# A change to a kernel

A Trainium2 kernel in raw Bass. Each change is traced through the code before it is run; then its result is given, and at the end why.

## The inputs

From the reference program:

~~~python
D_MODEL = 1024
BATCH = 1
SEQ = 256
DEPTH = 2
CHUNK = 64
Q_BLOCK = 128
EPS = 1e-6
A_HEADS = 8
A_HEAD_DIM = 64
A_WIDTH = A_HEADS * A_HEAD_DIM
KV_LATENT = 128
IDX_HEADS = 8
IDX_DIM = 64
TOPK_MAX = 256
B_WIDTH = D_MODEL - A_WIDTH
B_GROUPS = 4
B_GROUP_DIM = B_WIDTH // B_GROUPS
SGU_CHUNK = 128
POOL_WINDOWS = (2, 4, 8, 16)
C_GROUPS = len(POOL_WINDOWS)
C_GROUP_DIM = D_MODEL // C_GROUPS
N_GROUPS = 4
EXPERTS_PER_GROUP = 8
N_EXPERTS = N_GROUPS * EXPERTS_PER_GROUP
TOP_K_IN_GROUP = 2
D_EXPERT = 256
IN_SIZES = (A_WIDTH, KV_LATENT, IDX_HEADS * IDX_DIM, IDX_DIM, IDX_HEADS, B_WIDTH, B_WIDTH)
D_IN = sum(IN_SIZES)
IN_OFFSETS = tuple(int(o) for o in np.cumsum(IN_SIZES)[:-1])
N_EVEN = (DEPTH + 1) // 2
N_ODD = DEPTH // 2
kernel_name = "hybrid_dsa_sgu_pool_hmoe_trunk"
_drawn_inputs = setup_inputs
def setup_inputs(seed: int = 0) -> dict:
    key = jax.random.key(seed)
    ks = iter(jax.random.split(key, 32))
    f32 = jnp.float32
    D = D_MODEL
    def nrm(shape, scale):
        return jax.random.normal(next(ks), shape, f32) * scale
    def gain(shape):
        return 1.0 + 0.02 * jax.random.normal(next(ks), shape, f32)
    return {
        "x": nrm((BATCH, SEQ, D), 1.0),
        "c": nrm((BATCH, D), 1.0),
        "w_mod": nrm((DEPTH, D, 6 * D), 0.5 * D ** -0.5),
        "b_mod": nrm((DEPTH, 6 * D), 0.02),
        "norm_mix": gain((DEPTH, D)),
        "norm_ffn": gain((DEPTH, D)),
        "w_in": nrm((N_EVEN, D, D_IN), D ** -0.5),
        "kv_norm": gain((N_EVEN, KV_LATENT)),
        "w_kv_up": nrm((N_EVEN, KV_LATENT, 2 * A_HEAD_DIM), KV_LATENT ** -0.5),
        "sgu_norm": gain((N_EVEN, B_WIDTH)),
        "w_s": nrm((N_EVEN, B_GROUPS, SGU_CHUNK, SGU_CHUNK), SGU_CHUNK ** -0.5),
        "b_s": gain((N_EVEN, B_GROUPS, SGU_CHUNK)),
        "w_o": nrm((N_EVEN, D, D), D ** -0.5),
        "w_pool": nrm((N_ODD, C_GROUPS, C_GROUP_DIM, C_GROUP_DIM), C_GROUP_DIM ** -0.5),
        "pool_scale": gain((N_ODD, D)),
        "w_gr": nrm((DEPTH, D, N_GROUPS), D ** -0.5),
        "b_gr": nrm((DEPTH, N_GROUPS), 0.01),
        "w_er": nrm((DEPTH, D, N_EXPERTS), D ** -0.5),
        "b_er": nrm((DEPTH, N_EXPERTS), 0.01),
        "w_gate": nrm((DEPTH, N_EXPERTS, D, D_EXPERT), D ** -0.5),
        "w_up": nrm((DEPTH, N_EXPERTS, D, D_EXPERT), D ** -0.5),
        "w_down": nrm((DEPTH, N_EXPERTS, D_EXPERT, D), D_EXPERT ** -0.5),
        "norm_out": gain((D,)),
    }
def setup_inputs(seed=0):
    import zlib
    import numpy as np
    out = dict(_drawn_inputs(seed))
    spreads = {}
    factors = {'norm_mix': 3.066,
     'norm_ffn': 4.151,
     'kv_norm': 8.0,
     'sgu_norm': 8.0,
     'b_s': 7.337,
     'pool_scale': 5.902,
     'b_gr': 5.43,
     'b_er': 6.461,
     'norm_out': 2.812}
    for name, (base, spread) in spreads.items():
        noise = np.random.default_rng([zlib.crc32(name.encode()), seed]).standard_normal(out[name].shape)
        drawn = base * np.exp(spread * noise) if base else spread * noise
        out[name] = __import__('jax').numpy.asarray(drawn.astype(out[name].dtype))
    for name, factor in factors.items():
        out[name] = (out[name] * factor).astype(out[name].dtype)
    return out
~~~

## The kernel

This version passes the check below. Parts that the changes do not touch are left out, as marked.

~~~python
from contextlib import ExitStack
import concourse.bass as bass
from concourse import mybir
F32 = mybir.dt.float32
F32R = mybir.dt.float32r
I32 = mybir.dt.int32
ALU = mybir.AluOpType
ACT = mybir.ActivationFunctionType
AX = mybir.AxisListType.X
P = 128
EPS = 1e-6
CHUNK = 64
# ... lines 13 to 16 left out
def trunk(nc, x, c, w_mod, b_mod, norm_mix, norm_ffn, w_in, kv_norm, w_kv_up, sgu_norm, w_s, b_s, w_o,
          w_pool, pool_scale, w_gr, b_gr, w_er, b_er, w_gate, w_up, w_down, norm_out, out):
    T, D = x.shape[1:]
    L, NE, _, FE = w_gate.shape
    NG = w_gr.shape[2]
    EG = NE // NG
    TT, KT, FT = T // P, D // P, FE // P
    H, HD = 8, 64
    LAT = kv_norm.shape[1]
    HALF = 512
    SLOTS = 2 * T
    WIN = 64
    PASSES = T // WIN
    PADDED = SLOTS + WIN
# ... lines 31 to 33 left out
    RCOLS = EG + NE
    assert (T, D, L, NE, FE, NG, LAT, BW) == (256, 1024, 2, 32, 256, 4, 128, 512)
    with ExitStack() as ctx:
# ... lines 37 to 40 left out
        CH = 4
        XS = 4
        EDGE, REACH = 16, P + 16
        ring = sb("ring", [P, CH * KT * HALF])
        dn_w = sb("dn_w", [P, 2, FT, D])
        with nc.sbuf_tensor("early_w", [P, KT * HALF], F32) as early_w:
            pass
        xn_parts = sb("xn_parts", [P, 2, TT, D], F32R)
        sel = sb("sel", [P, TT, SLOTS], F32R)
        x_res = sb("x_res", [P, TT, D])
        xn = sb("xn", [P, TT, D])
        hT = sb("hT", [P, KT, T])
        gates = sb("gates", [P, 4, D])
# ... lines 54 to 56 left out
        before = sb("before", [P, P])
        slot_no = sb("slot_no", [P, SLOTS])
        rows = sb("rows", [P, D])
        wroute_room = sb("wroute", [P, L * KT * RCOLS + HD - RCOLS])
        join = sb("join", [P, RCOLS])
        broute = sb("broute", [P, L, RCOLS])
# ... lines 63 to 68 left out
        ab = sb("ab", [P, L, 4, KT])
        cs = sb("cs", [P, 3, KT])
# ... lines 71 to 82 left out
        win_i = sb("win_i", [1, PASSES * NE + 2], I32)
        eid_i = sb("eid_i", [1, PASSES * NE], I32)
        grp_i = sb("grp_i", [1, L], I32)
        ring_w = ring[:, :].rearrange("p (s w m) -> p s w m", s=CH, w=2)
        ring_k = ring[:, :].rearrange("p (s w k f) -> p s w k f", s=CH, w=2, k=KT)
        wroute = wroute_room[:, 0:L * KT * RCOLS].rearrange("p (l k n) -> p l k n", l=L, k=KT)
# ... lines 89 to 104 left out
        ws_raw = ar(3072, 512, g=4)
        score, keep, dist = ar(8192, 512, t=2), ar(8704, 512, t=2), ar(9216, 512, t=2)
        bsb, wsT = ar(9728, 512, g=4), ar(10240, 512, g=4)
        kiT, kT, v2 = ar(10752, 256), ar(11008, 256), ar(11264, 256, t=2)
        xnf = xn[:, :, :].rearrange("p a b -> p (a b)")
        catT = xnf.rearrange("p (k t) -> p k t", k=8)
# ... lines 111 to 116 stand in the diff
        th, gl = hflat[:, 0:FE], hflat[:, FE:2 * FE]
        act_s = hflat[:, 1024:1280].rearrange("p (t f) -> p t f", t=FT)
        actT = [v.rearrange("p (t s) -> p t s", t=FT) for v in (hflat[:, 1280:1536], ar(6656, 256))]
        raw_lg = (stage[:, 1, :], stage[:, 0, :])
        gate_a, gate_b, hot = hflat[:, 512:768], hflat[:, 768:1024], hflat[:, 1536:1792]
        pos_now, slot_gate = hflat[:, 1792:1793], hflat[:, 1793:1795]
# ... lines 123 to 127 left out
        asg1, asg2, asg, tot = v3(270, NE), v3(334, NE), v3(398, NE), rt[:, 526:526 + P]
        bank = [ctx.enter_context(nc.psum_tensor(f"bank{i}", [P, 512], F32)) for i in range(8)]
        mods = [(l, v) for l in range(L) for v in range(6)]
        def halves(vec):
            return [("mod", 2 * mods.index(vec) + part) for part in range(2)]
# ... lines 133 to 135 left out
        ATT, EARLY_W, ARENA_A, ARENA_B = CH, CH + 1, CH + 2, CH + 3
        second_down = [(xn[:, :, :], gates[:, 2 - l:4 - l, :]) for l in range(L)]
        last_down = [[v.rearrange("p t d -> p (t d)").rearrange("p (e t m) -> p e t m", e=2, t=FT) for v in rooms] for rooms in second_down]
        front = [(("mod", 0), 0), (("mod", 1), 1), (("mod", 2), 2), (("mod", 3), 3), (("in", "kv"), ATT), (("in", "qi"), EARLY_W),
                 (m2a, 0), (m2b, 1), (n0a, 2), (("in", "q"), ATT), (("in", "v"), 3), (n0b, 0), (("in", "u"), 1),
                 (("out", 0), EARLY_W), (m4a, 2), (m4b, 0), (("out", 1), 3), (m3a, 2), (m3b, 0), (m5a, 1), (n4b, 2), (m5b, ATT),
                 (n1a, ARENA_A), (n1b, ARENA_B), (n4a, ATT)]
        middle = [(m, slot) for m, slot in zip(halves((1, 2)) + halves((1, 3)) + halves((1, 5)), (0, 1, 3, 2, 0, 1))]
        plan, slots = zip(*front, *middle)
        FIRST = len(front)
        PAIRS = (((0, 2), (1, 3)), ((2, 3), (0, 1)))
        place = {key: n for n, key in enumerate(plan)}
        by_dve = [m2a, m2b, m4b, m3a, m3b, n4b, m5a, m5b]
        by_pe = [("mod", 0), ("mod", 1), ("mod", 2), ("mod", 3), ("in", "kv"), ("in", "qi"), n0a, ("in", "q"), n0b, ("in", "v"), m4a, ("in", "u"),
# ... lines 150 to 156 stand in the diff
            past = [plan[i] for i in range(n) if slot_of(i) == slot_of(n)]
            if not past:
                return
            key = past[-1]
            if key in by_dve:
                eng.wait_ge(S["dve_used"], by_dve.index(key) + 1)
            else:
                eng.wait_ge(S["chunk_done"], chunk_no[key] + 1)
        def slot_at(n):
            where = slot_of(n)
            if where in (ARENA_A, ARENA_B):
                return ar((where - ARENA_A) * KT * HALF, KT * HALF)
            return scratch if where == ATT else early_w if where == EARLY_W else ring[:, where * KT * HALF:(where + 1) * KT * HALF]
        def chunk_at(n):
            return slot_at(n).rearrange("p (k n) -> p k n", k=KT)
        def mod_at(n):
            return slot_at(n).rearrange("p (k n) -> p k n", k=KT // 2)
        def arrivals(n):
            return 16 * sum(chunk_dmas[i] for i in range(n + 1) if slot_of(i) == slot_of(n))
# ... lines 176 to 186 left out
        vec_sum[0, 4], vec_sum[0, 3], vec_sum[1, 4] = gates[:, 3, :], gates[:, 2, :], ar(8192, D)
# ... lines 188 to 201 left out
            columns_past = [v for v in past if v not in GATE and (vec in GATE or banks_of(v) == banks_of(vec))]
            if columns_past and columns.index(columns_past[-1]) < 2:
                eng.wait_ge(S["col_turned"], columns.index(columns_past[-1]) + 1)
            elif columns_past:
                eng.wait_ge(S["col_kept"], columns.index(columns_past[-1]) - 1)
        names = """c_in x_in early_in small_in late_in fold_done consts c_tanh csb_ready
            chunk_done bias_kept dve_used reduced xn_part1 xn_part2 wpool_in mod_split gate_done mod_kept col_turned col_kept ab_ready
            square_sum mean_sq inv_rms xn_ready xT_done hT_act hT_dve x_half x_ready
            ws_turned wsT_copied gain_row gain_ready
            qi_done qi_kept kv_sq kv_ms kv_inv wkv_ready kv_ready kt_turned kiT_ready kvnT_ready
            kup_done kup_kept q_done q_kept v_done v_kept v_poly v_tanh ln_ms ln_inv vln_ready
            u_done u_kept u_poly u_tanh u_ready score_done score_relu score_added
            att_done att_shift att_exp att_ready p_turned pT_ready pv_done cat_act ln_bias
            mix_done sgu_done sgu_kept bT_ready
            lg_done g_shift e_group e_pair_in e_pair asg_ready tot_done tot_ready off_done
            slot_ready sel_ready rows_turned rows_act rows_dve xg_done xg_act xg_dve xw_half win_ready
            row_done row_kept band_ready x_scaled out_dve out_stored scale_ready dve_own pool_own""".split()
        S = {n: sem(n) for n in names}
        chunk_in = [sem(f"chunk_in{i}") for i in range(CH + 4)]
        second_in = (chunk_in[EARLY_W], chunk_in[ATT])
        second_past = (arrivals(place["out", 0]), arrivals(place[n4a]))
        gate_in = [[sem(f"gate_in{l}_{i}") for i in range(2)] for l in range(L)]
        up_in = [[sem(f"up_in{l}_{i}") for i in range(2)] for l in range(L)]
        dn_in = [sem(f"dn_in{l}") for l in range(L)]
        last_in = [(second_in[l], up_in[l][0]) for l in range(L)]
        E = [{n: sem(f"{n}{l}") for n in ("xw_ready", "gate_done", "unit_done", "gu_tanh", "gl_ready", "act_ready", "act_turned",
                                          "actT_ready", "down_done", "y_kept", "y_hi", "y_lo", "places_step", "sel_kept",
                                          "slot_gate", "comb_done")} for l in range(L)]
        POOLED = (2, 3, 6, 7)
        def gather_bank(k):
            return bank[1 if k == 4 else 2 + k % 4]
        def head_at(place):
            return 2 * (place % (H // 2)) + place // (H // 2)
# ... lines 235 to 237 left out
            return PAIRS[l][b]
        def of_pair(view, l, b):
            first, second = pair_slots(l, b)
            return view[:, first:second + 1:second - first]
        EARLY, SMALL, LATE = 5, 3, 5 + 4 * L
# ... lines 243 to 251 stand in the diff
                dst, arrived = chunk_at(n), chunk_in[slot_of(n)]
# ... lines 253 to 260 stand in the diff
                elif what == "kv":
                    sp.dma_start(dst[:, :, 0:LAT], win_in[:, :, KV0:KV0 + LAT]).then_inc(arrived, 16)
                    sp.dma_start(dst[:, :, LAT:LAT + 72], win_in[:, :, KI0:KI0 + 72]).then_inc(arrived, 16)
                else:
                    a = {"qi": QI0, "q": Q0, "v": V0, "u": U0}[what]
                    sp.dma_start(dst, win_in[:, :, a:a + HALF]).then_inc(arrived, 16)
# ... lines 267 to 279 left out
            for n in range(FIRST - 1):
                slot_freed(sp, n)
                if slot_of(n) in (ARENA_A, ARENA_B) or plan[n] == m5b:
# ... lines 283 to 286 left out
            def expert_at(j):
                return sp.value_load(eid_i[0:1, bass.ds(j, 1)], min_val=0, max_val=NE - 2)
            for l in range(L):
                if l == 0:
                    sp.wait_ge(S["dve_used"], by_dve.index(n4b) + 1)
                else:
                    sp.wait_ge(S["mix_done"], 10)
                    down(l, 0)
                    sp.wait_ge(S["chunk_done"], chunk_no["mod", 19] + 1)
                gate_load(l, 0, 0)
                up_load(l, 0, 0)
                if l == 0:
                    slot_freed(sp, place[n4a])
                    chunk(place[n4a])
                    sp.wait_ge(S["dve_used"], by_dve.index(m5a) + 1)
                    sp.wait_ge(S["chunk_done"], chunk_no["out", 1] + 1)
                else:
                    sp.wait_ge(S["chunk_done"], chunk_no["mod", 23] + 1)
# ... lines 305 to 313 left out
                groups = sp.value_load(grp_i[0:1, l:l + 1], min_val=0, max_val=(PASSES - 1) * NE // XS) + NE // XS
# ... lines 315 to 337 left out
                for half in range(2):
                    for e in range(2):
                        sp.dma_start(last_down[l][half][:, e], w_down[l, NE - 2 + e].rearrange("(p t) d -> p t d", t=FT)[:, :, half * HALF:(half + 1) * HALF]
                                     ).then_inc(last_in[l][half], 16)
                if l == 0:
                    for n in range(FIRST, len(plan)):
                        if n >= FIRST + CH:
                            slot_freed(sp, n)
                        else:
                            sp.wait_ge(E[l]["unit_done"], groups * 2 - (slot_of(n) in pair_slots(l, 0)))
# ... lines 348 to 356 left out
        def _(pool):
            own = 0
            def done(ins):
                nonlocal own
                own += 1
                ins.then_inc(S["pool_own"], 1)
                pool.wait_ge(S["pool_own"], own)
            done(pool.memset(ident[:], 0.0))
            done(pool.affine_select(out=ident[:], in_=ident[:], compare_op=ALU.not_equal, fill=1.0, base=0,
                                    pattern=[[-1, P]], channel_multiplier=1))
# ... lines 367 to 378 left out
            pool.dma_start(rows[1:13], b_mod.rearrange("l (v d) -> (l v) d", v=6)).then_inc(S["early_in"], 16)
            for dst, src in ((rows[0:P:32], pool_scale[0].partition_broadcast(4)),
                             (rows[OUT_ROW:OUT_ROW + 1], norm_out.rearrange("(o d) -> o d", o=1)),
                             (rows[GAIN_ROW:GAIN_ROW + 1], norm_mix[1:2])):
                pool.dma_start(dst, src).then_inc(S["early_in"], 16)
            power(0)
# ... lines 385 to 394 stand in the diff
            pool.tensor_scalar(keep, dist, -1.0, 0.0, ALU.mult, ALU.max)
            done(pool.tensor_scalar(dist, dist, 0.0, None, ALU.max))
            done(pool.tensor_tensor(dist, dist, keep, ALU.add))
            done(pool.memset(wsT[CHUNK:P, :, 0:CHUNK], 0.0))
            done(pool.iota(rank[:], [[-1, 8]], base=8, channel_multiplier=0, allow_small_or_imprecise_dtypes=True))
            done(pool.iota(lane[:], [[0, 1]], base=0, channel_multiplier=1, allow_small_or_imprecise_dtypes=True))
            done(pool.tensor_scalar(lane[WIN:P, :], lane[WIN:P, :], -float(WIN), None, ALU.add))
# ... lines 402 to 408 stand in the diff
                pool.dma_start(dst, src, allow_slow_non_contiguous=True).then_inc(S["small_in"], 16)
            pool.wait_ge(S["kv_ms"], 1)
            pool.tensor_tensor(stat[:, 10:12], stat[:, 8:10], mhalf[:], ALU.pow).then_inc(S["kv_inv"], 1)
            pool.wait_ge(S["chunk_done"], chunk_no["in", "q"] + 1)
            for dst, src in ((sgug[:], sgu_norm[0].rearrange("(g p) -> p g", p=P)),
                             (bsb[:, 0:2], b_s[0, 0:2].partition_broadcast(P)),
                             (bsb[:, 2:4], b_s[0, 2:4].partition_broadcast(P)),
                             (gain_col[:, 1], norm_ffn[0].rearrange("(p k) -> p k", k=KT)),
# ... lines 417 to 424 stand in the diff
            pool.wait_ge(S["ln_ms"], 1)
            pool.tensor_tensor(stat[:, 18:20], stat[:, 16:18], mhalf[:], ALU.pow).then_inc(S["ln_inv"], 1)
            inner, first = band[:, :, 0:EDGE], band[:, :, EDGE:EDGE + REACH]
            done(pool.memset(first, 1.0))
            for g in range(4):
                win = 2 ** (g + 1)
                done(pool.affine_select(out=first[:, g, :], in_=first[:, g, :], compare_op=ALU.is_ge, fill=0.0, base=0,
                                        pattern=[[1, REACH]], channel_multiplier=-1))
                done(pool.affine_select(out=first[:, g, :], in_=first[:, g, :], compare_op=ALU.is_ge, fill=0.0, base=win - 1,
                                        pattern=[[-1, REACH]], channel_multiplier=1))
                done(pool.tensor_scalar(inner[:, g, :], first[:, g, 0:EDGE], 1.0 / win, None, ALU.mult))
                for j in range(win - 1):
                    pool.tensor_scalar(first[:, g, j:j + 1], first[:, g, j:j + 1], 1.0 / (j + 1), None, ALU.mult)
# ... lines 438 to 443 stand in the diff
            power(3)
            for t in range(TT):
                pool.wait_ge(S["mean_sq"], 5 + t)
                pool.tensor_tensor(stat[:, 4 + t:5 + t], stat[:, 2 + t:3 + t], mhalf[:, 0:1], ALU.pow).then_inc(S["inv_rms"], 1)
        @block.tensor
        def _(pe):
            def arrived(key):
                n = place[key]
                pe.wait_ge(chunk_in[slot_of(n)], arrivals(n))
                return chunk_at(n)
            def turned(src, t, k, natural):
                return src[:, t, k * P:(k + 1) * P] if natural else src[:, t, :].rearrange("p (q k) -> p k q", k=KT)[:, k]
            def by_quadrant(v, q, natural):
                return v.rearrange("p (k q i) -> p q k i", q=4, i=32)[:, q] if natural else v[:, q * KT * 32:(q + 1) * KT * 32]
            def quadrant(vec, q):
                to = bank[banks_of(vec)[0]][32 * q:32 * q + 32, 0:KT * 32]
                return to.rearrange("p (k i) -> p k i", k=KT) if vec in NATURAL else to
# ... lines 461 to 467 stand in the diff
                    last = part == 1
                    r = ident[:, BIAS_ROW[vec]:BIAS_ROW[vec] + 1].to_broadcast([P, 32])
                    if vec in GATE:
                        for half in range(2):
                            at = slice(half * HALF, (half + 1) * HALF)
                            for q in range(4):
                                k = part * 4 + q
                                ins = pe.matmul(bank[half][32 * q:32 * q + 32, :], cs[:, 2, k:k + 1].to_broadcast([P, 32]),
                                                w[:, q, at], start=not last, stop=last)
                            for q in range(0 if last else 4):
                                part_at = slice(half * HALF + q * P, half * HALF + (q + 1) * P)
                                ins = pe.matmul(bank[half][32 * q:32 * q + 32, q * P:(q + 1) * P], r, rows[:, part_at],
                                                start=False, stop=False)
                    else:
# ... lines 482 to 487 stand in the diff
                        if not last and vec not in late_bias:
                            if vec == turns[0]:
                                pe.wait_ge(S["early_in"], 16 * EARLY)
                            for q in range(4):
                                ins = pe.matmul(quadrant(vec, q), r, by_quadrant(rows[:, :], q, natural), start=False, stop=False)
# ... lines 493 to 506 left out
            def gate(vec, half):
                at = slice(half * HALF, (half + 1) * HALF)
                pe.wait_ge(S["mod_split"], 2 * split.index(vec) + half + 1)
                pe.matmul(bank[half][:, :], pick4[:].to_broadcast([P, P]), gates[:, GATE[vec], at], start=True, stop=True
                          ).then_inc(S["gate_done"], 1)
            def turn(n, natural=False):
                pe.wait_ge(S["xn_ready"], n // 2 + 1)
                for kk in range(4):
                    for k in (2 * kk, 2 * kk + 1):
                        for t in range(TT):
                            a = (k % 2) * T + t * P
                            ins = pe.transpose(bank[2 + kk][:, a:a + P], turned(xn, t, k, natural), ident[:])
                    ins.then_inc(S["xT_done"], 1)
            def pooled():
                pe.wait_ge(S["band_ready"], 1)
                pe.wait_ge(S["xn_ready"], 2)
                for kk in range(4):
                    inner, first = band[:, kk, 0:EDGE], band[:, kk, EDGE:EDGE + REACH]
                    for k in (2 * kk, 2 * kk + 1):
                        a, b = (k % 2) * T, POOLED[kk]
# ... lines 527 to 530 left out
            def turn_raw(l, tiles=range(TT)):
                for t in tiles:
                    pe.wait_ge(S["x_ready"], 2 * TT * l + t + 1)
                    for kk in range(4):
                        for k in (2 * kk, 2 * kk + 1):
                            a = (k % 2) * T + t * P
                            ins = pe.transpose(bank[2 + kk][:, a:a + P], turned(x_res, t, k, False), ident[:])
# ... lines 538 to 549 left out
            def by_channel(key, banks, first_done, before_second):
                w = arrived(key)
                for m in range(4):
# ... lines 553 to 557 left out
                    if m == 1:
                        ins.then_inc(first_done, 1)
                        if key == ("in", "qi"):
# ... lines 561 to 574 left out
            ins.then_inc(S["gain_row"], 1)
# ... lines 576 to 578 left out
            w = arrived(("in", "kv"))
# ... lines 580 to 586 left out
            by_channel(("in", "qi"), (6, 7), S["qi_done"], (S["gain_ready"], 1))
# ... lines 588 to 607 left out
            ins.then_inc(S["ws_turned"], 1)
# ... lines 609 to 617 left out
            pe.wait_ge(S["wsT_copied"], 1)
# ... lines 619 to 630 left out
            def project_v(t):
                w = arrived(("in", "v"))
# ... lines 633 to 636 left out
            def project_u(i):
                w = arrived(("in", "u"))
# ... lines 639 to 644 left out
            def turn_p(v):
# ... lines 646 to 652 left out
                for i in range(4):
                    src = att0[:, places[i], :] if v < 2 else att1[:, places[i % 2], (i // 2) * P:(i // 2 + 1) * P]
                    ins = pe.transpose(b[:, i * P:(i + 1) * P], src, ident[:])
# ... lines 656 to 693 left out
            for half in range(2):
                w = arrived(("out", half))
                for part, t in ((0, 0), (0, 1), (1, 0), (1, 1)) if half == 0 else ((0, 0), (1, 0), (0, 1), (1, 1)):
                    if half == 0 and (part, t) == (1, 0):
                        pe.wait_ge(S["bT_ready"], 1)
                    if half == 1 and (part, t) == (0, 0):
                        reduce((0, 3))
                    for k in range(4 * part, 4 * part + 4):
                        ins = pe.matmul(bank[(3, 4, 6, 7)[2 * half + t]][:, :], catT[:, k, t * P:(t + 1) * P], w[:, k, :],
                                        start=(k == 0), stop=(k == KT - 1))
                    if part == 1:
# ... lines 705 to 708 left out
            def rows_of(pair, b):
                for r, v in enumerate(pair):
                    for t in range(TT):
                        ins = pe.matmul(bank[b][:, r * T + t * P:r * T + (t + 1) * P], v[:, t:t + 1].to_broadcast([P, P]), ident[:],
                                        start=True, stop=True)
# ... lines 714 to 720 stand in the diff
                                        start=(k == 0), stop=(k == KT - 1))
                        if k == KT - 1:
                            ins.then_inc(S["fold_done"], 1)
                def raw_logits():
                    for n, k in enumerate(by_arrival):
                        hT_ready(2 * l + 2, k)
                        at = (l * KT + k) * RCOLS
                        ins = pe.matmul(bank[6][HD * (n % 2):HD * (n % 2) + HD, 0:T], wroute_room[:, at:at + HD], hT[:, k, :],
                                        start=(n < 2), stop=(n >= KT - 2))
                    ins.then_inc(S["lg_done"], 1)
                def join_halves():
                    pe.wait_ge(S["xn_part1"], 3 * l + 2)
                    for t in range(TT):
                        ins = pe.matmul(bank[6][:, T + t * 64:T + t * 64 + RCOLS], raw_lg[l][:, t * P:(t + 1) * P], join[:], start=True, stop=True)
# ... lines 735 to 747 left out
                pe.matmul(bank[6][0:NE, P:2 * P], a0, ones[:], start=True, stop=False)
                pe.matmul(bank[6][0:NE, P:2 * P], a1, ones[:], start=False, stop=True).then_inc(S["tot_done"], 1)
                pe.matmul(b[:, 0:NE], before[:], a0, start=True, stop=False)
                pe.matmul(b[:, NE:2 * NE], ones[:], a0, start=False, stop=False)
                pe.matmul(b[:, NE:2 * NE], before[:], a1, start=False, stop=False)
                pe.wait_ge(S["tot_ready"], l + 1)
                pe.matmul(b[:, 0:2 * NE].rearrange("p (r e) -> p r e", r=2), tot[0:NE, :],
                          before[0:NE, 0:NE].unsqueeze(1).to_broadcast([NE, 2, NE]), start=False, stop=True).then_inc(S["off_done"], 1)
                pe.matmul(bank[6][:, 0:NE], tot[0:NE, :], before[0:NE, 0:NE], start=True, stop=True)
                pe.matmul(bank[6][:, NE:2 * NE], ones[:], a0, start=True, stop=False)
                pe.matmul(bank[6][:, NE:2 * NE], ones[:], a1, start=False, stop=True).then_inc(S["off_done"], 1)
# ... lines 759 to 765 left out
                def gathered(k, t):
                    for part in range(2):
                        ins = pe.matmul(gather_bank(k)[:, :], turned(xn_parts[:, part], t, k, False), sel[:, t, :],
                                        start=(t == 0 and part == 0), stop=(t == TT - 1 and part == 1))
# ... lines 770 to 784 left out
            def experts(l):
# ... lines 786 to 839 left out
                def combine(p, b, last=False):
# ... lines 841 to 844 left out
                    for n in range(2):
                        pe.wait_ge(e["y_lo"], p * 2 + (n + 1))
                        for t in range(TT):
                            for part in range(2):
                                ins = pe.matmul(bank[4 + 2 * n + t][:, :], sel[:, b, t * P:(t + 1) * P],
                                                xn_parts[:, part, b, n * HALF:(n + 1) * HALF],
                                                start=(isinstance(p, int) and p == 0 and part == 0), stop=(last and part == 1))
# ... lines 852 to 882 left out
                groups = pe.value_load(grp_i[0:1, l:l + 1], min_val=0, max_val=(PASSES - 1) * NE // XS) + NE // XS
# ... lines 884 to 910 left out
        def _(act):
            def parts(vec):
                act.wait_ge(S["chunk_done"], chunk_no["mod", 2 * mods.index(vec) + 1] + 1)
# ... lines 914 to 919 left out
            def keep_column(vec):
                if vec in reduced:
                    act.wait_ge(S["reduced"], reduced.index(vec) + 1)
                else:
                    act.wait_ge(S["chunk_done"], chunk_no["mod", 2 * mods.index(vec) + 1] + 1)
                act.copy(blocks(stage_of(vec), vec), by_block(bank[banks_of(vec)[0]][:, 0:KT * 32], vec)).then_inc(S["col_kept"], 1)
            def squares(n):
                for half in range(2):
                    for t in range(TT):
# ... lines 929 to 932 left out
                        at = slice(half * HALF, (half + 1) * HALF)
                        act.activation(ar((9216 if n else 0) + t * D + half * HALF, HALF), x_res[:, t, at], ACT.Square,
                                       accum_out=stat[:, 20 + 2 * half + t:21 + 2 * half + t]).then_inc(S["square_sum"], 1)
            def modulated(n, l, which, dst, shifted=True):
# ... lines 937 to 940 left out
                for k in range(4):
                    act.wait_ge(S["xT_done"], 4 * n + k // 2 + 1)
                    src, a = bank[(POOLED[k // 2] if n == 2 else 2 + k // 2)][:, (k % 2) * T:(k % 2 + 1) * T], ab[:, l, which, k:k + 1]
                    if shifted:
                        ins = act.activation(dst[:, k, :], src, ACT.Identity, scale=a, bias=ab[:, l, which + 1, k:k + 1])
                    else:
                        ins = act.activation(dst[:, k, :], src, ACT.Identity, scale=a)
                    ins.then_inc(S["hT_act"], 1)
            act.wait_ge(S["c_in"], 16)
            act.activation(cs[:, 1, :], cs[:, 0, :], ACT.Tanh, scale=0.5).then_inc(S["c_tanh"], 1)
# ... lines 951 to 957 left out
            act.wait_ge(S["chunk_done"], chunk_no["in", "kv"] + 1)
# ... lines 959 to 966 left out
            for i, ready in enumerate((S["qi_done"], None)):
                if ready is not None:
                    act.wait_ge(ready, 1)
                else:
                    act.wait_ge(S["chunk_done"], chunk_no["in", "qi"] + 1)
                act.copy(flat(qiT[:, 2 * i:2 * i + 2, :]), bank[6 + i][:, :]).then_inc(S["qi_kept"], 1)
            act.wait_ge(S["ws_turned"], 1)
# ... lines 974 to 976 left out
            act.copy(wsT[CHUNK:P, :, CHUNK:P], turned_ws[CHUNK:P, :, CHUNK:P]).then_inc(S["wsT_copied"], 1)
# ... lines 978 to 1023 left out
            def keep_heads(t):
                act.wait_ge(S["pv_done"], 2 * t + 2)
                for b in range(2):
                    at = slice(b * HD, (b + 1) * HD)
                    act.copy(catT[at, 0:4, t * P:(t + 1) * P], bank[3 + b][at, :].rearrange("p (k q) -> p k q", k=4)
# ... lines 1029 to 1068 left out
            def experts(l):
                e = E[l]
                def window(p, b):
                    for h in range(2):
                        start = act.value_load(win_i[0:1, bass.ds(p * 2 + h, 1)], min_val=0, max_val=SLOTS)
# ... lines 1074 to 1085 left out
                def high_y(p, b):
                    if not isinstance(p, int) or p >= 2:
                        act.wait_ge(e["comb_done"], p - 1)
                    for n in range(2):
                        at = slice(n * HALF, (n + 1) * HALF)
                        act.wait_ge(e["y_kept"], p * 2 + (n + 1))
                        act.copy(xn_parts[:, 0, b, at], y_s[:, b, at]).then_inc(e["y_hi"], 1)
# ... lines 1093 to 1108 left out
                def gathered(k):
                    act.wait_ge(S["xg_done"], KT * l + k + 1)
                    act.activation(xgT[:, k, 0:SLOTS], gather_bank(k)[:, :], ACT.Identity,
                                   scale=ab[:, l, 2, k:k + 1], bias=ab[:, l, 3, k:k + 1]).then_inc(S["xg_act"], 1)
                for part, ready in enumerate((S["xw_half"], e["xw_ready"])):
                    at = slice(4 * part, 4 * part + 4)
                    gathered(4 * part), gathered(4 * part + 2)
                    if part == 0:
                        act.wait_ge(S["win_ready"], l + 1)
                        starts = [act.value_load(win_i[0:1, h:h + 1], min_val=0, max_val=SLOTS) for h in range(2)]
                    act.wait_ge(S["xg_act"], 4 * l + 2 * part + 2)
                    act.wait_ge(S["xg_dve"], 4 * l + 2 * part + 2)
                    for h in range(2):
                        ins = act.copy(xw[:, 0, h, at], xgT[:, at, bass.ds(starts[h], WIN)])
                    ins.then_inc(ready, 1)
                groups = act.value_load(grp_i[0:1, l:l + 1], min_val=0, max_val=(PASSES - 1) * NE // XS) + NE // XS
# ... lines 1125 to 1141 left out
        def _(dve):
            own = 0
            def done(ins):
                nonlocal own
                own += 1
                ins.then_inc(S["dve_own"], 1)
                dve.wait_ge(S["dve_own"], own)
            tt, ts, stt = dve.tensor_tensor, dve.tensor_scalar, dve.scalar_tensor_tensor
            def mean_square(n):
                dve.wait_ge(S["square_sum"], 2 * TT * n + TT)
                done(ts(stat[:, 0:2], stat[:, 20:22], 1.0 / D, EPS, ALU.mult, ALU.add))
                dve.wait_ge(S["square_sum"], 2 * TT * n + 2 * TT)
                stt(stat[:, 2:4], stat[:, 22:24], 1.0 / D, stat[:, 0:2], ALU.mult, ALU.add).then_inc(S["mean_sq"], 1)
# ... lines 1155 to 1172 left out
            def shift_column(l, which):
                column = turned_column((l, which // 2 * 3), 0)
                if (l, which) == (1, 0):
                    dve.wait_ge(S["band_ready"], 1)
# ... lines 1177 to 1196 left out
            def modulated(n, l, which, dst, shifted=True):
                for k in range(4, KT):
                    dve.wait_ge(S["xT_done"], 4 * n + k // 2 + 1)
                    src, a = bank[(POOLED[k // 2] if n == 2 else 2 + k // 2)][:, (k % 2) * T:(k % 2 + 1) * T], ab[:, l, which, k:k + 1]
                    if shifted:
                        ins = ts(dst[:, k, :], src, a, ab[:, l, which + 1, k:k + 1], ALU.mult, ALU.add)
                    else:
                        ins = ts(dst[:, k, :], src, a, None, ALU.mult)
                    ins.then_inc(S["hT_dve"], 1)
            def accumulate(vec, part, steps=range(KT // 2)):
                acc, r = vec_sum[vec], BIAS_ROW[vec]
                key = halves(vec)[part]
                if part == 0 and vec == (0, 2):
                    done(ts(acc, rows[:, :], ident[:, r:r + 1], None, ALU.mult))
                elif part == 0:
                    dve.wait_ge(S["bias_kept"], ((0, 3), (0, 5)).index(vec) + 1)
                dve.wait_ge(chunk_in[slot_of(place[key])], arrivals(place[key]))
                for kk in steps:
                    k = part * (KT // 2) + kk
                    w = mod_at(place[key])[:, kk, :]
                    if kk == 0 and part == 1 and halves(vec)[0] in by_pe:
                        ins = ts(acc, w, cs[:, 2, k:k + 1], None, ALU.mult)
                    else:
                        ins = stt(acc, w, cs[:, 2, k:k + 1], acc, ALU.mult, ALU.add)
                    if kk < KT // 2 - 1:
                        done(ins)
                    else:
                        ins.then_inc(S["dve_used"], 1)
                        dve.wait_ge(S["dve_used"], by_dve.index(key) + 1)
            def residual(gate, n, b, tmp, ready, value):
                t, at = n % 2, slice(n // 2 * HALF, (n // 2 + 1) * HALF)
                dve.wait_ge(ready, value)
                y = tmp[:, t * HALF:(t + 1) * HALF]
                done(tt(y, bank[b][:, :], gates[:, gate, at], ALU.mult))
                ins = tt(x_res[:, t, at], x_res[:, t, at], y, ALU.add)
# ... lines 1232 to 1235 left out
            done(stt(cs[:, 1, :], cs[:, 1, :], 1.0, cs[:, 0, :], ALU.add, ALU.mult))
            ts(cs[:, 2, :], cs[:, 1, :], 0.5, None, ALU.mult).then_inc(S["csb_ready"], 1)
# ... lines 1238 to 1240 left out
            dve.wait_ge(S["gain_row"], 1)
# ... lines 1242 to 1245 left out
            dve.tensor_copy(gain_col[:, 3, :], spread.rearrange("p (k i) -> p k i", k=KT)[:, :, 0]).then_inc(S["gain_ready"], 1)
# ... lines 1247 to 1336 left out
            dve.wait_ge(S["late_in"], 16 * LATE)
            dve.wait_ge(S["sgu_done"], 1)
            for g in range(4):
                src = bank[3 + g // 2][:, (g % 2) * T:(g % 2 + 1) * T].rearrange("p (n i) -> p n i", n=2)
                ins = stt(catT[:, 4 + g, :].rearrange("p (n i) -> p n i", n=2), src, sgug[:, g:g + 1],
# ... lines 1342 to 1361 left out
            def first_max(oh, src, mx, eq):
                n = src.shape[1]
                top = rt_m[:, 0:n]
                done(dve.tensor_reduce(mx, src, AX, ALU.max))
                done(tt(eq, src, mx.unsqueeze(2).to_broadcast([P, n, EG]), ALU.is_equal))
                done(tt(eq, eq, rank[:].unsqueeze(1).to_broadcast([P, n, EG]), ALU.mult))
                done(dve.tensor_reduce(top, eq, AX, ALU.max))
                done(tt(oh, eq, top.unsqueeze(2).to_broadcast([P, n, EG]), ALU.is_equal))
            def route(l):
# ... lines 1371 to 1382 left out
                done(tt(shift_lg, bank[(0, 7)[l]][:, 0:RCOLS], shift_lg, ALU.add))
                low_parts(0)
                dve.wait_ge(S["lg_done"], 2 * l + 2)
                lg = v3(0, RCOLS)
                for t in range(TT):
                    ins = stt(lg[:, t, :], bank[6][:, T + t * 64:T + t * 64 + RCOLS], stat[:, 4 + t:5 + t], shift_lg, ALU.mult, ALU.add)
                done(ins)
                G1 = NG + 1
                def by_group(a, n):
                    return rt[:, a:a + TT * n * EG].rearrange("p (t g e) -> p t g e", t=TT, g=n)
                def rows8(a, n):
                    return rt[:, a:a + TT * n * EG].rearrange("p (r e) -> p r e", e=EG)
                pg, top1, top2, lead = rt[:, 108:110], rt[:, 80:80 + TT * G1], rt[:, 668:668 + TT * NG], v3(676, NG)
                first_max(rows8(176, G1), rows8(0, G1), top1, rows8(462, G1))
                oh1, oh2, e2 = by_group(176, G1), by_group(552, NG), by_group(112, NG)
                ohg, oh1 = oh1[:, :, 0, 0:NG], oh1[:, :, 1:G1]
                done(stt(e2, oh1, FAR, by_group(0, G1)[:, :, 1:G1], ALU.mult, ALU.add))
                first_max(rows8(552, NG), rows8(112, NG), top2, rows8(462, NG))
                chosen = ohg.unsqueeze(3).to_broadcast([P, TT, NG, EG])
                per_group = [a.rearrange("p t (g e) -> p t g e", g=NG) for a in (asg, asg1, asg2)]
# ... lines 1403 to 1408 left out
                dve.tensor_copy(tot[0:NE, :], bank[6][0:NE, P:2 * P]).then_inc(S["tot_ready"], 1)
                group_top, expert_top = top1.rearrange("p (t g) -> p t g", t=TT)[:, :, 0:1], top1.rearrange("p (t g) -> p t g", t=TT)[:, :, 1:G1]
                tt(v3(90, NG), lg[:, :, 0:NG], group_top.to_broadcast([P, TT, NG]), ALU.subtract).then_inc(S["g_shift"], 1)
# ... lines 1412 to 1416 left out
                off, cnt, counts = rt[:, 690:722], rt[:, 722:723], rt[:, 0:NE]
                slot = [slot1, slot2]
                for a in (asg1, asg2):
                    ins = tt(a, a, bank[7][:, 0:2 * NE].rearrange("p (t e) -> p t e", t=TT), ALU.mult)
# ... lines 1421 to 1425 left out
                for t in range(TT):
                    s1, s2 = slot[0][:, t:t + 1], slot[1][:, t:t + 1]
                    done(ts(pick[:, t, :], slot_no[:], s2, None, ALU.is_equal))
                    stt(sel[:, t, :], slot_no[:], s1, pick[:, t, :], ALU.is_equal, ALU.add).then_inc(S["sel_ready"], 1)
                dve.wait_ge(S["off_done"], 2 * l + 2)
                dve.tensor_copy(off, bank[6][:, 0:NE])
                done(dve.tensor_copy(counts, bank[6][:, NE:2 * NE]))
                done(dve.tensor_reduce(cnt, counts, AX, ALU.max))
                for h in range(2):
                    at = slice(h * WIN, (h + 1) * WIN)
                    ts(pos_off[at], off[at].rearrange("p (m h) -> p h m", h=2)[:, h], 1.0, None, ALU.add)
                    dve.tensor_copy(pos_cnt[at], counts[at].rearrange("p (m h) -> p h m", h=2)[:, h])
                shifts, over = rt[:, 660:660 + PASSES], rt[:, 664:664 + PASSES - 1]
                for p in range(1, PASSES):
                    ins = ts(over[:, p - 1:p], cnt, float(WIN * p), float(WIN), ALU.is_gt, ALU.mult)
# ... lines 1441 to 1445 left out
                for p in range(PASSES):
                    ts(win_i[0:1, p * NE:(p + 1) * NE], off[0:1, :], shifts[0:1, p:p + 1], float(SLOTS), ALU.add, ALU.min)
                ts(grp_i[0:1, l:l + 1], shifts[0:1, 0:1], NE / XS / WIN, None, ALU.mult).then_inc(S["win_ready"], 1)
                dve.wait_ge(S["chunk_done"], chunk_no[n1b if l == 0 else ("mod", 23)] + 1)
                dve.memset(xgT[:, :, SLOTS:PADDED], 0.0)
                for k in range(1, KT, 2):
                    if k == 5:
                        dve.wait_ge(S["e_group"], l + 1)
                        done(dve.tensor_reduce(rt[:, 106:108], v3(98, NG), AX, ALU.add))
# ... lines 1455 to 1462 left out
                    ts(xgT[:, k, 0:SLOTS], gather_bank(k)[:, :], ab[:, l, 2, k:k + 1], ab[:, l, 3, k:k + 1],
                       ALU.mult, ALU.add).then_inc(S["xg_dve"], 1)
                positions()
            def positions():
# ... lines 1467 to 1470 left out
                for q in range(PASSES):
                    at = slice(q * NE // 2, (q + 1) * NE // 2)
                    ins = ts(pos_in[:, at], pos_cnt, pos_row[:, q:q + 1], None, ALU.is_gt)
                done(ins)
                for q in range(PASSES):
                    at = slice(q * NE // 2, (q + 1) * NE // 2)
                    ins = stt(pos[:, at], pos_off, pos_row[:, q:q + 1], pos_in[:, at], ALU.add, ALU.mult)
                done(ins)
            def experts(l):
# ... lines 1480 to 1501 left out
                def keep_y(p, b):
# ... lines 1503 to 1505 left out
                    for n in range(2):
                        at = slice(n * HALF, (n + 1) * HALF)
                        dve.wait_ge(e["down_done"], p * 2 + (n + 1))
                        stt(y_s[:, b, at], bank[n][:, :], slot_gate[:, b:b + 1], gates[:, 2 * l + 1, at], ALU.mult, ALU.mult
                            ).then_inc(e["y_kept"], 1)
                    for n in range(2):
                        at = slice(n * HALF, (n + 1) * HALF)
                        dve.wait_ge(e["y_hi"], p * 2 + (n + 1))
                        tt(xn_parts[:, 1, b, at], y_s[:, b, at], xn_parts[:, 0, b, at].bitcast(F32), ALU.subtract
# ... lines 1515 to 1534 left out
                groups = dve.value_load(grp_i[0:1, l:l + 1], min_val=0, max_val=(PASSES - 1) * NE // XS) + NE // XS
# ... lines 1536 to 1543 left out
            def combined(l):
                for i in range(4):
                    t, at = i % 2, slice((i // 2) * HALF, (i // 2 + 1) * HALF)
                    dve.wait_ge(S["mix_done"], (2, 10)[l] + i + 1)
                    ins = tt(x_res[:, t, at], x_res[:, t, at], bank[4 + i][:, :], ALU.add)
# ... lines 1549 to 1555 left out
            for half in range(2):
                at = slice(half * HALF, (half + 1) * HALF)
                tt(gates[:, 2, at], bank[half][:, :], rows[:, at], ALU.mult).then_inc(S["mod_split"], 1)
# ... lines 1559 to 1566 left out
            done(ts(stat[:, 0:2], stat[:, 20:22], 1.0 / D, EPS, ALU.mult, ALU.add))
            dve.wait_ge(S["row_kept"], 2)
            for t in range(TT):
                at = slice(t * HALF, (t + 1) * HALF)
                tt(xn[:, 0, at], x_res[:, 0, at], gates[:, 0, at], ALU.mult).then_inc(S["x_scaled"], 1)
                dve.wait_ge(S["square_sum"], 2 * TT * 4 + TT + t + 1)
                stt(stat[:, 2 + t:3 + t], stat[:, 22 + t:23 + t], 1.0 / D, stat[:, t:t + 1], ALU.mult, ALU.add).then_inc(S["mean_sq"], 1)
            dve.wait_ge(S["inv_rms"], 6)
            stt(xn[:, 1, :], x_res[:, 1, :], stat[:, 5:6], gates[:, 0, :], ALU.mult, ALU.mult).then_inc(S["out_dve"], 1)
INPUTS = ["x", "c", "w_mod", "b_mod", "norm_mix", "norm_ffn", "w_in", "kv_norm", "w_kv_up", "sgu_norm", "w_s", "b_s", "w_o",
          "w_pool", "pool_scale", "w_gr", "b_gr", "w_er", "b_er", "w_gate", "w_up", "w_down", "norm_out"]
# ... lines 1578 to 1591 left out
~~~

## The check

Each version is built for the chip and then run in the instruction-level simulator with its race detector on. The run must end, and the outputs must be finite and agree with the reference within bounds. A version can fail by a data race, a semaphore race, a deadlock, NaN or inf, wrong values, a read of memory that it has not written, or a refusal by the build. The simulator fills memory that was never written with NaN and refuses most reads of bytes that still belong to an earlier tile. The race detector takes semaphore waits and drains, with what follows from them, as order. Queue order serves between TensorE's matmuls and transposes, except in the row-tile case below; on another engine it does not order a compute instruction's write after an earlier compute instruction's read, whatever the distance. It also counts as data races, when nothing orders them, two engines on one PSUM bank and 32-partition quadrant, reads included; two matmuls from different row tiles of one tiling mode into one bank and quadrant; and two Pool instructions in which different Q7 cores both read or both write the same 16 partitions, the cores being counted from each operand's start partition. A wait on an engine's compute instruction covers its earlier compute instructions. Most reads of SBUF or PSUM bytes last written under another tensor's name are refused, padding included.

## Change 1, to the kernel above

~~~diff
--- before.py
+++ after.py
@@ -111,6 +111,8 @@
         xgT = ar(0, KT * PADDED, k=8)
         y_s, by_token = ar(4608, 2048, b=2), ar(7168, 1024, r=4)
         xw = arena[:, 9216:11264].rearrange("p (b e k s) -> p b e k s", b=2, e=2, k=KT)
+        wgr_raw = [before[:, l * KT * NG:(l + 1) * KT * NG] for l in range(L)]
+        wer_raw = [slot_no[:, l * KT * NE:(l + 1) * KT * NE] for l in range(L)]
         slot1, slot2, gate1, gate2 = rt[:, 724:726], rt[:, 726:728], rt[:, 266:268], rt[:, 268:270]
         hflat = hT[:, :, :].rearrange("p k t -> p (k t)")
         pick = hflat[:, 0:2 * SLOTS].rearrange("p (t s) -> p t s", t=TT)
@@ -150,7 +152,8 @@
                  ("out", 0), ("out", 1), n1a, n1b, n4a] + [m for m, slot in middle]
         assert sorted(by_dve + by_pe, key=str) == sorted(plan, key=str)
         chunk_no = {key: n for n, key in enumerate(by_pe)}
-        chunk_dmas = [2 if key == ("in", "kv") else 1 for key in plan]
+        LAST_MOD = ("mod", 3)
+        chunk_dmas = [2 if key in (("in", "kv"), LAST_MOD) else 1 for key in plan]
         def slot_of(n):
             return slots[n]
         def slot_freed(eng, n):
@@ -243,9 +246,10 @@
         block = ctx.enter_context(nc.Block())
         @block.sync
         def _(sp):
-            sp.dma_start(cs[:, 0, :], c.rearrange("b (p k) -> p (b k)", p=P)).then_inc(S["c_in"], 16)
             for t in range(TT):
                 sp.dma_start(x_res[:, t, :], x[0, t * P:(t + 1) * P, :]).then_inc(S["x_in"], 16)
+                if t == 0:
+                    sp.dma_start(cs[:, 0, :], c.rearrange("b (p k) -> p (b k)", p=P)).then_inc(S["c_in"], 16)
             win_in = w_in[0].rearrange("(p k) n -> p k n", k=KT)
             def chunk(n):
                 kind, what = plan[n]
@@ -253,8 +257,11 @@
                 if kind == "mod":
                     l, v = mods[what // 2]
                     k = what % 2 * (KT // 2)
-                    sp.dma_start(mod_at(n), w_mod[l].rearrange("(p k) n -> p k n", k=KT)[:, k:k + KT // 2, v * D:(v + 1) * D]
-                                 ).then_inc(arrived, 16)
+                    step = KT // 2 // chunk_dmas[n]
+                    for part in range(chunk_dmas[n]):
+                        at = part * step
+                        sp.dma_start(mod_at(n)[:, at:at + step], w_mod[l].rearrange("(p k) n -> p k n", k=KT)[:, k + at:k + at + step, v * D:(v + 1) * D]
+                                     ).then_inc(arrived, 16)
                 elif kind == "out":
                     sp.dma_start(dst, w_o[0].rearrange("(k p) n -> p k n", p=P)[:, :, what * HALF:(what + 1) * HALF]
                                  ).then_inc(arrived, 16)
@@ -385,10 +392,6 @@
             pool.tensor_tensor(join[:], ident[:, 0:RCOLS], ident[:, HD:HD + RCOLS], ALU.add)
             pool.memset(wroute_room[:], 0.0)
             pool.memset(broute[:, :, NG:EG], FAR)
-            done(pool.memset(before[:], 1.0))
-            done(pool.affine_select(out=before[:], in_=before[:], compare_op=ALU.is_gt, fill=0.0, base=0,
-                                    pattern=[[1, P]], channel_multiplier=-1))
-            done(pool.iota(slot_no[:], [[1, SLOTS]], base=0, channel_multiplier=0, allow_small_or_imprecise_dtypes=True))
             for t in range(TT):
                 done(pool.iota(dist[:, t, :], [[-1, T]], base=t * P, channel_multiplier=1,
                                allow_small_or_imprecise_dtypes=True))
@@ -402,7 +405,7 @@
             pool.memset(win_i[0:1, PASSES * NE:PASSES * NE + 2], 0)
             done(pool.iota(eid_i[:], [[0, PASSES], [1, NE]], base=0, channel_multiplier=0))
             pool.sem_inc(S["consts"], 1)
-            pool.wait_ge(chunk_in[slot_of(3)], arrivals(3))
+            pool.wait_ge(chunk_in[EARLY_W], arrivals(place["in", "qi"]))
             for dst, src in ((kvg[:], kv_norm[0].rearrange("(p o) -> p o", o=1)),
                              (wkv[:, 0, :], w_kv_up[0]),
                              (ws_raw, w_s[0].rearrange("g i j -> i g j"))):
@@ -417,8 +420,8 @@
                              (gain_col[:, 2], norm_ffn[1].rearrange("(p k) -> p k", k=KT))):
                 pool.dma_start(dst, src, allow_slow_non_contiguous=True).then_inc(S["late_in"], 16)
             for l in range(L):
-                for dst, src in ((wroute[:, l, :, 0:NG], w_gr[l].rearrange("(p k) n -> p k n", k=KT)),
-                                 (wroute[:, l, :, EG:RCOLS], w_er[l].rearrange("(p k) n -> p k n", k=KT)),
+                for dst, src in ((wgr_raw[l], w_gr[l].rearrange("(p k) n -> p (k n)", k=KT)),
+                                 (wer_raw[l], w_er[l].rearrange("(p k) n -> p (k n)", k=KT)),
                                  (broute[:, l, 0:NG], b_gr[l].partition_broadcast(P)),
                                  (broute[:, l, EG:RCOLS], b_er[l].partition_broadcast(P))):
                     pool.dma_start(dst, src).then_inc(S["late_in"], 16)
@@ -438,6 +441,15 @@
                 done(pool.tensor_scalar(first[:, g, win - 1:REACH], first[:, g, win - 1:REACH], 1.0 / win, None, ALU.mult))
                 pool.tensor_tensor(inner[:, g, :], inner[:, g, :], ident[:, 0:EDGE], ALU.subtract)
                 done(pool.tensor_tensor(first[:, g, 0:P], first[:, g, 0:P], ident[:], ALU.subtract))
+            pool.wait_ge(S["late_in"], 16 * LATE)
+            for l in range(L):
+                pool.tensor_copy(wroute[:, l, :, 0:NG], wgr_raw[l].rearrange("p (k n) -> p k n", k=KT))
+                ins = pool.tensor_copy(wroute[:, l, :, EG:RCOLS], wer_raw[l].rearrange("p (k n) -> p k n", k=KT))
+            done(ins)
+            done(pool.memset(before[:], 1.0))
+            done(pool.affine_select(out=before[:], in_=before[:], compare_op=ALU.is_gt, fill=0.0, base=0,
+                                    pattern=[[1, P]], channel_multiplier=-1))
+            done(pool.iota(slot_no[:], [[1, SLOTS]], base=0, channel_multiplier=0, allow_small_or_imprecise_dtypes=True))
             pool.sem_inc(S["band_ready"], 1)
             power(1)
             power(2)
@@ -461,7 +473,8 @@
             def vector(vec, parts=(0, 1)):
                 for part in parts:
                     key = halves(vec)[part]
-                    arrived(key)
+                    if key != LAST_MOD:
+                        arrived(key)
                     w = mod_at(place[key])
                     if part == 0:
                         free_banks(pe, vec)
@@ -482,6 +495,8 @@
                         natural = vec in NATURAL
                         for kk in range(4):
                             k = part * 4 + kk
+                            if key == LAST_MOD and kk % 2 == 0:
+                                pe.wait_ge(chunk_in[slot_of(place[key])], arrivals(place[key]) - 16 + 8 * kk)
                             for q in range(4):
                                 ins = pe.matmul(quadrant(vec, q), cs[:, 2, k:k + 1].to_broadcast([P, 32]), by_quadrant(w[:, kk, :], q, natural),
                                                 start=not last and kk == 0, stop=last and kk == 3)
@@ -714,7 +729,7 @@
                 ins.then_inc(S["rows_turned"], 1)
             def route(l):
                 def fold(channels=range(KT)):
-                    pe.wait_ge(S["late_in"], 16 * LATE)
+                    pe.wait_ge(S["band_ready"], 1)
                     pe.wait_ge(S["ab_ready"], 2 * l + 2)
                     for k in channels:
                         ins = pe.matmul(bank[(0, 7)[l]][:, 0:RCOLS], ab[:, l, 3, k:k + 1].to_broadcast([P, P]), wroute[:, l, k, :],
~~~

### Trace

1. Hunks in diff order.
 - Views `wgr_raw` (in `before`) and `wer_raw` (in `slot_no`) are added.
 - `LAST_MOD = ("mod", 3)` gets 2 DMAs in `chunk_dmas`.
 - SP issues the `c` load after the first `x` tile.
 - `chunk` splits a mod load into `chunk_dmas[n]` DMAs on one `arrived`.
 - The Pool setup of `before` and `slot_no` leaves the start.
 - The Pool wait before the small loads moves from slot 3 to `chunk_in[EARLY_W]`.
 - The router weights load into the raw views.
 - Pool waits `late_in`, copies into `wroute`, then builds `before` and `slot_no`, ahead of `band_ready`.
 - `vector` skips `arrived` for `LAST_MOD` and waits at kk 0 and 2.
 - `fold` waits `band_ready` instead of `late_in`.

2. Raw views. `KT*NG` = 32, so `before` columns 0:32 and 32:64 of 128 are used. `KT*NE` = 256, so `slot_no` columns 0:256 and 256:512 of 512 are used. Source `"(p k) n -> p (k n)"` gives [128, 32] and [128, 256], matching the destinations. The copies split them back as [128, 8, 4] and [128, 8, 32]. `wroute[:, l, :, 0:NG]` is [128, 8, 4]. `EG:RCOLS` is 8:40, which is 32 columns. The shapes match, all in SBUF and F32, legal for Pool.

3. Are the raw bytes written before the copies read them, and are they left alone until then? `pool.wait_ge(S["late_in"], 16 * LATE)` has LATE = 5 + 8 = 13. The late list holds sgug, two bsb loads, two gain columns (5), and four per layer (8), 13 in all. The total admits only the case where all have landed. The old memset, affine_select and iota on these tensors are gone from the start, so no earlier printed write collides with the DMAs.

4. Pool rebuild. The four copies are followed by `done(ins)`, whose wait on the last copy covers the earlier ones, so `memset(before[:])` and the iota on `slot_no` follow their reads. Each rebuild step has its own `done`. The copies write `wroute` after the early `memset(wroute_room[:])`, with several `done` waits between them. All operands start at partition 0, so each Q7 core stays on its own 16 partitions.

5. Readers of the moved constants. PE route matmuls read `before[:]`. DVE reads `slot_no[:]` in `ts(pick[:, t, :], slot_no[:], ...)`. In route, DVE waits `lg_done` at 2l+2, and a PE increment of that covers earlier PE waits, `band_ready` in `fold` included. `sem_inc(S["band_ready"])` comes after the iota's `done`. The call order of `raw_logits` and `fold` is not printed, so nothing is taken from it. No printed use of `before` or `slot_no` is earlier than route.

6. Can `fold` waiting on `band_ready` deadlock? Pool reaches it after `kv_ms`, `chunk_done` for ("in","q"), `ln_ms` and `late_in`. These are attention-stage events that precede layer 0's routing. `late_in` needs only Pool's own DMAs. `power(1)` still comes after `band_ready`, as it did, and the added Pool work waits on nothing from route. No printed cycle appears.

7. Pool's moved wait. Front index 5 is `("in","qi")`, first in EARLY_W, so `arrivals` = 16. The next user, `("out", 0)`, is issued only after `slot_freed`, which waits for chunk_done of qi. PE finishes qi only after its own wait for 16. A single DMA's full 16 meets Pool's wait. SP issues qi with no past user of the slot, so no cycle forms here.

8. SP reorder. `c_in` has one DMA of 16 and ACT waits 16. Moving it behind x tile 0 changes only the time. The `x_in` waits are not printed and its increments are unchanged.

9. Split mod load. For every other mod chunk `step` = 4 and one DMA. For ("mod",3), n = 3, slot 3, `k` = 4, `step` = 2. Part 0 writes rows 0:2 of `mod_at(3)` from source k 4:6, and part 1 writes rows 2:4 from 6:8. Both end with `.then_inc(arrived, 16)` on `chunk_in[3]`. SP issues them back to back with no wait between. `arrivals(3)` = 16*2 = 32. The next slot-3 user, ("in","v"), gets 48, and `slot_freed` holds it until chunk_done of ("mod",3). Totals agree for later users.

10. PE side. `mods[1]` is (0, 1), part 1, so `halves` gives ("mod",3) there. The contents of `GATE` are not printed; the new waits for `LAST_MOD` stand in the column branch, so this vector likely takes it. With `arrivals - 16 + 8*kk`:
 - kk = 0: 32 - 16 + 0 = 16
 - kk = 1: no wait
 - kk = 2: 32 - 16 + 16 = 32
 - kk = 3: no wait
The kk = 2 wait is the full total and proves both halves. The kk = 0 wait asks for 16 of a possible 32.

11. Does 16 prove that part 0 landed? Matmuls for kk = 0 and 1 read `w[:, 0, :]` and `w[:, 1, :]`, which part 0 writes. Both DMAs are in flight on `chunk_in[3]`, and each spreads +1s over 16 SDMA engines. The Trainium skill's page "DMA: Bandwidth & Descriptors" states that completion is not FIFO per issuing engine. It also says that with two DMAs in flight on one semaphore, the wait for the first's count can pass on the second's early engine completions while the first's data is stale. Sharing the SP queue does not cure it. Nothing else stands between: PE skips `arrived`, and `free_banks` runs only for part == 0. So increments of part 1 can meet the wait meant for part 0.

12. Is this pattern elsewhere in printed waits? ("in","kv") has two DMAs but PE waits for `arrivals` = 32, the total. `late_in` and `early_in` are waited as totals, and each slot has its own semaphore. Only the new kk = 0 wait stops midway through two unordered increments.

13. Weighing. The raw-view reuse, the moved constants, the Pool wait and the slot totals close on printed lines. The fault is the wait for 16 on `chunk_in[3]`, which either of two unordered DMAs can satisfy. It is met early, in the last of the first four mod chunks. Its form is a wait that different increments can meet, and the unordered read of `w[:, 0]` and `w[:, 1]` is its consequence. If the simulator lands both in issue order, the values would be right, but a detector that follows completions separately should report the semaphore. The forecast is a semaphore race, with some chance of a pass if same-queue DMA increments are taken as ordered.

Verdict before the run: it fails with a semaphore race (chance of passing: 22 in 100).

### Result

The version failed with a semaphore race.

~~~text
SemaphoreRace: PE (I-707) waits for semaphore $208 chunk_in3 >= 16, which can be met by SP (I-58) (incremented it to 16) and also by SP (I-59) (incremented it to 32): on hardware the wait may pass after either.
~~~

## Trying a fix

Steps 10, 11 and 13 found it: PE's I-707 is the kk = 0 wait for 16 on `chunk_in3` ($208), which SP's I-58 and I-59, the two half loads, can each meet. The halves need separate semaphores; `chunk_in[ARENA_A]` is idle until `n1a`, and reusing it allocates none.

~~~diff
--- before.py
+++ after.py
@@ -154,5 +154,5 @@
         chunk_no = {key: n for n, key in enumerate(by_pe)}
         LAST_MOD = ("mod", 3)
-        chunk_dmas = [2 if key in (("in", "kv"), LAST_MOD) else 1 for key in plan]
+        chunk_dmas = [2 if key in (("in", "kv"), n1a) else 1 for key in plan]
         def slot_of(n):
             return slots[n]
@@ -258,9 +258,11 @@
                     l, v = mods[what // 2]
                     k = what % 2 * (KT // 2)
-                    step = KT // 2 // chunk_dmas[n]
-                    for part in range(chunk_dmas[n]):
+                    parts = 2 if plan[n] == LAST_MOD else 1
+                    step = KT // 2 // parts
+                    for part in range(parts):
                         at = part * step
+                        landed = chunk_in[ARENA_A] if part < parts - 1 else arrived
                         sp.dma_start(mod_at(n)[:, at:at + step], w_mod[l].rearrange("(p k) n -> p k n", k=KT)[:, k + at:k + at + step, v * D:(v + 1) * D]
-                                     ).then_inc(arrived, 16)
+                                     ).then_inc(landed, 16)
                 elif kind == "out":
                     sp.dma_start(dst, w_o[0].rearrange("(k p) n -> p k n", p=P)[:, :, what * HALF:(what + 1) * HALF]
@@ -497,5 +499,5 @@
                             k = part * 4 + kk
                             if key == LAST_MOD and kk % 2 == 0:
-                                pe.wait_ge(chunk_in[slot_of(place[key])], arrivals(place[key]) - 16 + 8 * kk)
+                                pe.wait_ge(chunk_in[slot_of(place[key]) if kk else ARENA_A], 16)
                             for q in range(4):
                                 ins = pe.matmul(quadrant(vec, q), cs[:, 2, k:k + 1].to_broadcast([P, 32]), by_quadrant(w[:, kk, :], q, natural),
~~~

Each wait for 16 now counts one half. `n1a` is issued after `("in", "v")`, whose `slot_freed` wait follows both PE waits, so its increment cannot meet the wait for 16. Its `chunk_dmas` entry of 2 makes its total 32; slot 3 counts 16, then 32 for `("in", "v")`. The risks are a left-out use of `chunk_dmas` or of the `ARENA_A` count, and a second fault in the moved constants. Both look less likely than a pass. Chance of passing: 84 in 100.

The patched version passed the check.

The run confirms that the two waits, now on separate semaphores, race no more and that the counts with `n1a` at 32 hold in the simulator; the version was not run on a chip. The patch cures the fault: both loads stay in flight together, and the first multiplies still wait for their own half only. It gives up one semaphore per slot, since `chunk_in[ARENA_A]` now serves slot 3 as well. The printed code shows no other place to mend.

## Why change 1 failed

A wait for at least a count proves a given DMA only if no other increment can fill that count; one the wait did not count is safe only when ordered after the wait or after the increments it counted. The second half's was ordered after neither. The Trainium skill's "DMA: Bandwidth & Descriptors" gives the ground: completion follows no issue order, and only the full count shows that all data landed.

Before the change one DMA loaded the chunk, and `arrived(key)` waited for its whole count.

By that page a chip can be harmed: early engine completions of the second DMA can pass the wait while rows 0:2 are partly stale.

The trace in hindsight. The forecast of the trace was right, and steps 10 and 11 decided it. Step 10 placed `("mod", 3)` in the column branch although the contents of `GATE` are left out; the message, which reports a PE wait on that semaphore for 16, settles that. It also settles the doubt in step 13 whether the detector takes increments of DMAs issued on one queue as ordered: it does not. Steps 3 to 7 closed the moved constants, the raw weight views and the Pool wait. The patched version keeps those lines unchanged and passes, so the check raises nothing against them. Step 5 left the order of `raw_logits` and `fold` open, since their calls are left out.

To carry over. When a change splits one load into several DMAs on one semaphore and adds a wait for part of their total, check whether a later DMA's increments can meet that wait. Issue order on the same queue does not exclude it; the full total or a separate semaphore for the part shows that the part has landed, and so does the wait for the part if the later DMA is issued only after that wait or after the part's full count has arrived. A semaphore borrowed for the part needs its next increments ordered after the wait or after the increments that the wait counts, and its later totals raised.
